# A change to a kernel

A Trainium2 kernel in raw Bass. Each change is traced through the code before it is run; then its result is given, and at the end why.

## The inputs

From the reference program:

~~~python
D_MODEL = 1024
BATCH = 1
SEQ = 256
DEPTH = 2
HEAD_DIM = 64
CONV_CH = D_MODEL // 4
FOX_HEADS = (D_MODEL // 4) // HEAD_DIM
DIL_HEADS = (D_MODEL // 2) // HEAD_DIM
FOX_W = FOX_HEADS * HEAD_DIM
DIL_W = DIL_HEADS * HEAD_DIM
CONV_K = 31
DIL_CONFIGS = ((128, 1), (512, 4), (2048, 16))
BLK = 128
ROPE_THETA = 10000.0
D_FF = 2816
ALPHA = (2 * DEPTH) ** 0.25
BETA = (8 * DEPTH) ** -0.25
LN_EPS = 1e-5
FORGET_BIAS_CENTER = 3.0
IN_WIDTHS = (CONV_CH, CONV_CH, FOX_W, FOX_W, FOX_W, FOX_HEADS, DIL_W, DIL_W, DIL_W)
IN_COLS = sum(IN_WIDTHS)
SPLIT_POINTS = tuple(int(v) for v in np.cumsum(IN_WIDTHS)[:-1])
kernel_name = "hymba_style_conv_fox_dilated_deepnorm"
_drawn_inputs = setup_inputs
def setup_inputs(seed: int = 0) -> dict:
    key = jax.random.key(seed)
    ks = jax.random.split(key, 12)
    f32 = jnp.float32
    x = jax.random.normal(ks[0], (BATCH, SEQ, D_MODEL), f32)
    w_in = jax.random.normal(ks[1], (DEPTH, D_MODEL, IN_COLS), f32) * D_MODEL ** -0.5
    w_o = jax.random.normal(ks[2], (DEPTH, D_MODEL, D_MODEL), f32) * (D_MODEL ** -0.5) * BETA
    forget_bias = FORGET_BIAS_CENTER + 0.5 * jax.random.normal(ks[3], (DEPTH, FOX_HEADS), f32)
    conv_w = jax.random.normal(ks[4], (DEPTH, CONV_K, CONV_CH), f32) * CONV_K ** -0.5
    conv_b = 0.02 * jax.random.normal(ks[5], (DEPTH, CONV_CH), f32)
    conv_ln_g = 1.0 + 0.02 * jax.random.normal(ks[6], (DEPTH, CONV_CH), f32)
    conv_ln_b = 0.02 * jax.random.normal(ks[7], (DEPTH, CONV_CH), f32)
    ffn_w_in = jax.random.normal(ks[8], (DEPTH, 2, D_MODEL, 2 * D_FF), f32) * D_MODEL ** -0.5
    ffn_w_out = jax.random.normal(ks[9], (DEPTH, 2, D_FF, D_MODEL), f32) * (D_FF ** -0.5) * BETA
    ln_g = 1.0 + 0.02 * jax.random.normal(ks[10], (DEPTH, 3, D_MODEL), f32)
    ln_b = 0.02 * jax.random.normal(ks[11], (DEPTH, 3, D_MODEL), f32)
    return {"x": x, "w_in": w_in, "w_o": w_o, "forget_bias": forget_bias,
            "conv_w": conv_w, "conv_b": conv_b, "conv_ln_g": conv_ln_g,
            "conv_ln_b": conv_ln_b, "ffn_w_in": ffn_w_in, "ffn_w_out": ffn_w_out,
            "ln_g": ln_g, "ln_b": ln_b}
def setup_inputs(seed=0):
    import zlib
    import numpy as np
    out = dict(_drawn_inputs(seed))
    spreads = {}
    factors = {'conv_b': 8.0, 'conv_ln_g': 22.221, 'conv_ln_b': 22.446, 'forget_bias': 26.488}
    for name, (base, spread) in spreads.items():
        noise = np.random.default_rng([zlib.crc32(name.encode()), seed]).standard_normal(out[name].shape)
        drawn = base * np.exp(spread * noise) if base else spread * noise
        out[name] = __import__('jax').numpy.asarray(drawn.astype(out[name].dtype))
    for name, factor in factors.items():
        out[name] = (out[name] * factor).astype(out[name].dtype)
    return out
~~~

## The kernel

This version passes the check below. Parts that the changes do not touch are left out, as marked.

~~~python
from contextlib import ExitStack
import numpy as np
import concourse.bass as bass
from concourse import mybir
F32 = mybir.dt.float32
F32R = mybir.dt.float32r
ALU = mybir.AluOpType
ACT = mybir.ActivationFunctionType
AX = mybir.AxisListType
P = 128
SEQ, D, DEPTH = 256, 1024, 2
T = SEQ // P
KT = D // P
BANK = 512
HALVES = D // BANK
HD = 64
CONV_CH, FOX_H, DIL_H, CONV_K = 256, 4, 8, 31
CB = CONV_CH // P
D_FF = 2816
CHUNK = 256
NCH = D_FF // CHUNK
ALPHA = (2 * DEPTH) ** 0.25
SCALE = (0.5, 1.0, 0.5)
EPS = 1e-5
MASKED = -(2.0 ** 100)
COL_CONV, COL_FQK, COL_FV = 0, 512, 1024
COL_CQ = COL_FV + FOX_H * HD + FOX_H
COL_CK, COL_CV = COL_CQ + DIL_H * HD, COL_CQ + 2 * DIL_H * HD
FVF = FOX_H * HD + FOX_H
FFN_UNITS = 3 * NCH
MIX_UNITS = 15
BASE = {0: 0, 1: FFN_UNITS, 2: FFN_UNITS + MIX_UNITS}
UNITS = 2 * FFN_UNITS + MIX_UNITS
RING = 3
UNIT = 4 * BANK
SLOT = KT * FVF
assert UNITS % RING == 0 and all(b % RING == 0 for b in BASE.values()) and SLOT >= UNIT
SLOTS = [("head", 0), ("head", 1), ("head", 2), ("head", 3), ("head", 4), ("head", 5), ("fq", 0), ("fk", 0),
         ("head", 6), ("head", 7), ("conv", 0), ("head", 8), ("head", 9), ("convy", 0), ("head", 10),
         ("head", 11)]
CONV_SLOT = SLOTS.index(("conv", 0))
STEPS = len(SLOTS) + 2
HEADS = DIL_H + FOX_H
FILL = {0: [(8, 0, 0), (8, 0, 1)], 1: [(8, 1, 0)], 2: [(8, 1, 1), (9, 0, 0)], 3: [(9, 0, 1)],
# ... lines 45 to 48 left out
TAIL = [(14, 0, 0), (14, 0, 1), (13, 1, 1), (14, 1, 0), (14, 1, 1)]
HI_AT = {1: 10, 3: 11, 6: 12, 10: 13, 12: 14, 15: 15}
FQK_AT = {4: 0, 5: 1}
FV_AT = {6: 0, 8: 1}
LF_STEP = 9
BEGIN_AT = {7: 0, 9: 1}
FREES_AT = {0: 7, 8: 10}
WO_KT = {11: (4, 5), 12: (6, 7), 13: (0, 1), 14: (2, 3)}
Y_KT = (4, 5, 6, 7, 2, 3)
RSTD_AT, RSTD_CONV = (0, 4, 6), 2
EARLY = P
CAUSAL = 3 * P
TAPS_AT = {}
# ... lines 62 to 80 left out
    def tri(m):
        return np.concatenate([m[0:P, 0:P], m[P:, :]], axis=1)
    le = (np.arange(P)[:, None] <= np.arange(P)[None, :]).astype(np.float32)
    after = tri((q > k).astype(np.float32))
# ... lines 85 to 87 left out
def trunk(nc, x, w_in, w_o, ffn_in, ffn_out, ln_gb, conv_wb, rows, consts, out):
    with ExitStack() as ctx:
        def sb(name, shape, dt=F32):
            return ctx.enter_context(nc.sbuf_tensor(name, shape, dt))
        def sem(name):
            return ctx.enter_context(nc.semaphore(name))
        raw = sb("raw", [P, RING, SLOT])
        w_hi = sb("w_hi", [P, RING, SLOT], F32R)
        w_lo = sb("w_lo", [P, RING, SLOT], F32R)
        xn = sb("xn", [P, T, D])
        xT_hi = sb("xT_hi", [P, KT, SEQ], F32R)
        xT_lo = sb("xT_lo", [P, KT, SEQ], F32R)
# ... lines 100 to 109 left out
        cst = sb("cst", [P, consts.shape[1]])
# ... lines 111 to 144 left out
        bank = [ctx.enter_context(nc.psum_tensor(f"bank{i}", [P, BANK], F32)) for i in range(4)]
        ybank = [ctx.enter_context(nc.psum_tensor(f"ybank{i}", [P, BANK], F32)) for i in range(4)]
# ... lines 147 to 157 left out
        def counted(name, n):
            s = sem(name)
            per[name] = n
            return s
        raw_loaded = [counted(f"raw_loaded{i}", 32 * UNITS // RING) for i in range(RING)]
        hi_done = counted("hi_done", UNITS)
        lo_done = counted("lo_done", UNITS)
        unit_used = counted("unit_used", UNITS)
        gu_done = counted("gu_done", 2 * NCH * T)
# ... lines 167 to 179 left out
        xn_ready = counted("xn_ready", 3 * T * HALVES)
        xT_psum = counted("xT_psum", 3 * T * HALVES)
        xT_hi_done = counted("xT_hi_done", 3 * T * HALVES)
        xT_ready = counted("xT_ready", 3 * T * HALVES)
# ... lines 184 to 208 left out
        yaT_hi_done = counted("yaT_hi_done", 1)
        yaT_ready = counted("yaT_ready", 1)
        s_done = counted("s_done", HEADS)
        mx_ready = counted("mx_ready", HEADS)
        exp_done = counted("exp_done", HEADS)
        rden_done = counted("rden_done", HEADS)
        p_ready = counted("p_ready", HEADS)
        pT_psum = counted("pT_psum", HEADS)
        pT_ready = counted("pT_ready", HEADS)
        pv_done = counted("pv_done", HEADS)
        y_hi_done = counted("y_hi_done", HEADS // 2)
        y_ready = counted("y_ready", HEADS // 2)
        x0_loaded = sem("x0_loaded")
        x1_loaded = sem("x1_loaded")
        cst_loaded = sem("cst_loaded")
        tables_loaded = sem("tables_loaded")
        setup_done = sem("setup_done")
        pool_setup = sem("pool_setup")
        loads_begun = sem("loads_begun")
        stored = sem("stored")
        def count(s, l, k):
            return l * per[s.name] + k
        def unit_count(l, u):
            return l * UNITS + u + 1
        def slot_load(l, u_static, c=0):
            return (l * (UNITS // RING) + u_static // RING + c + 1) * 32
        block = ctx.enter_context(nc.Block())
        @block.sync
        def _(eng):
            w_in_v = w_in.rearrange("l (k p) n -> l p k n", p=P)
            ffn_in_v = ffn_in.rearrange("l w (k p) (g n) -> (l w) g p k n", p=P, g=2)
            ffn_out_v = ffn_out.rearrange("l w (k p) n -> (l w) p k n", p=P)
            w_o_v = w_o.rearrange("l (k p) n -> l p k n", p=P)
            ln_gb_v = ln_gb.rearrange("l j n -> (l j) n")
            def wait_apart(semaphore, value):
                eng.wait_ge(semaphore, value)
                eng.sem_inc(loads_begun, 1)
            def wait_slot(l, u):
                wait_apart(lo_done, unit_count(l, u))
            def load_ffn_in(l, w, u_static, u, half, c):
                wait_slot(l, u)
                s = u_static % RING
                for g in range(2):
                    dst = raw[:, s, 0:UNIT].rearrange("p (k g n) -> p k g n", k=4, g=2)[:, :, g, :]
                    src = ffn_in_v[bass.ds(2 * l + w, 1), g, :, 4 * half:4 * half + 4, bass.ds(c * CHUNK, CHUNK)]
                    eng.dma_start(dst, src.rearrange("a p k n -> (a p) k n")).then_inc(raw_loaded[s], 16)
            def load_ffn_out(l, w, u_static, u, c):
                wait_slot(l, u)
                s = u_static % RING
                for j in range(2):
                    dst = raw[:, s, 0:UNIT].rearrange("p (k n) -> p k n", k=2)[:, j, :]
                    src = ffn_out_v[bass.ds(2 * l + w, 1), :, bass.ds(2 * c + j, 1), :]
                    eng.dma_start(dst, src.rearrange("a p k n -> (a p) (k n)")).then_inc(raw_loaded[s], 16)
            def load_gb(l, j):
                wait_apart(xn_ready, count(xn_ready, l, 4 * j + 4))
                eng.dma_start(gb[:, :, :].rearrange("p a n -> p (a n)"),
                              ln_gb_v[bass.ds(3 * l + j, 1), :].broadcast_to([P, 2 * D])).then_inc(gb_loaded, 16)
            def ffn(l, w):
                b = BASE[2 * w]
                load_ffn_in(l, w, b, b, 0, 0)
                load_ffn_in(l, w, b + 1, b + 1, 1, 0)
                with eng.Fori(1, NCH) as c:
                    load_ffn_in(l, w, b + 2, b + 3 * c - 1, 0, c)
                    load_ffn_in(l, w, b + 3, b + 3 * c, 1, c)
                    load_ffn_out(l, w, b + 4, b + 3 * c + 1, c - 1)
                load_gb(l, 2 * w)
                load_ffn_out(l, w, b + FFN_UNITS - 1, b + FFN_UNITS - 1, NCH - 1)
            def load_unit(l, u, view, source):
                wait_slot(l, BASE[1] + u)
                k = source.shape[1] // 2
                for j in range(2):
                    eng.dma_start(view[:, j * k:j * k + k, :], source[:, j * k:j * k + k, :])\
                       .then_inc(raw_loaded[u % RING], 16)
            def mixer(l):
                w_l = w_in_v[bass.ds(l, 1)].rearrange("a p k n -> (a p) k n")
                o_l = w_o_v[bass.ds(l, 1)].rearrange("a p k n -> (a p) k n")
                for g, col in enumerate((COL_CONV, COL_CQ, COL_CK, COL_CV, COL_FQK)):
                    for half in range(2):
                        u = 2 * g + half
                        view = raw[:, u % RING, 0:UNIT].rearrange("p (k n) -> p k n", k=4)
                        load_unit(l, u, view, w_l[:, 4 * half:4 * half + 4, col:col + BANK])
                    if g == 0:
                        eng.dma_start(small[:, :], rows[bass.ds(l, 1), 0, :].broadcast_to([P, rows.shape[2]]))\
                           .then_inc(small_loaded, 16)
                        eng.dma_start(cwb[:, :, :].rearrange("p c k -> p (c k)"),
                                      conv_wb[bass.ds(l, 1)].rearrange("a p n -> (a p) n")).then_inc(small_loaded, 16)
                load_gb(l, 1)
                view = raw[:, 10 % RING, :].rearrange("p (k n) -> p k n", k=KT)
                load_unit(l, 10, view, w_l[:, :, COL_FV:COL_FV + FVF])
                for u, (k0, _) in WO_KT.items():
                    view = raw[:, u % RING, 0:UNIT].rearrange("p (k n) -> p k n", k=2)
                    load_unit(l, u, view, o_l[:, k0:k0 + 2, :])
            eng.dma_start(xn[:, 0, :], x[0:P, :]).then_inc(x0_loaded, 16)
            eng.dma_start(cst[:, 0:EARLY], consts[:, 0:EARLY]).then_inc(cst_loaded, 16)
            for l in range(DEPTH):
                ffn(l, 0)
                mixer(l)
                ffn(l, 1)
            for t in range(T):
                eng.wait_ge(xn_ready, count(xn_ready, DEPTH, HALVES * (t + 1)))
                eng.dma_start(out[t * P:(t + 1) * P, :], xn[:, t, :]).then_inc(stored, 16)
            eng.wait_ge(stored, 16 * T)
        @block.tensor
        def _(eng):
            def wait_unit(l, u):
                eng.wait_ge(lo_done, unit_count(l, u) + RING)
            def frees(first, signal):
                if signal is not None:
                    first.then_inc(signal, 1)
            def transposes(dst, blocks, last_unit=None):
                for n, blk in enumerate(blocks):
                    m = eng.transpose(dst[:, n * P:(n + 1) * P], blk, ident)
                    if n == 0:
                        frees(m, last_unit)
                return m
            def stage_x(l, j, t):
                for h in range(HALVES):
                    if t > 0:
                        eng.wait_ge(xT_ready, count(xT_ready, l, 4 * j + h + 1))
                    eng.wait_ge(xn_ready, count(xn_ready, l, 4 * j + 2 * t + h + 1))
                    blocks = [xn[:, t, (4 * h + k) * P:(4 * h + k + 1) * P] for k in range(4)]
                    transposes(bank[2 + h], blocks, unit_used if t == h == 0 else None).then_inc(xT_psum, 1)
            def open_sums():
                eng.wait_ge(zeros_ready, 1)
                for y in ybank:
                    m = eng.matmul(y[:, :], ident, hid[:, :, :].rearrange("p t n -> p (t n)"), start=True, stop=True)
                m.then_inc(sum_open, 1)
            def project(dst, slot, half, t, width=BANK, kts=4, last_unit=None, parts=("hi", "lo"),
                        ks=None, onto=False):
                wh = w_hi[:, slot, 0:kts * width].rearrange("p (k n) -> p k n", k=kts)
# ... lines 339 to 352 left out
                return m
            def first_unit(l, j, t, dst):
                n = 4 * j + 2 * t + 1
                eng.wait_ge(xT_hi_done, count(xT_hi_done, l, n))
                project(dst, 0, 0, t, parts=("hi",))
                eng.wait_ge(xT_ready, count(xT_ready, l, n))
                return project(dst, 0, 0, t, parts=("lo",))
            def out_product(slot, aT, t, ends=None, last_unit=None, halves=range(HALVES)):
                aT_hi, aT_lo = aT
                wh = w_hi[:, slot, 0:UNIT].rearrange("p (k n) -> p k n", k=2)
                wl = w_lo[:, slot, 0:UNIT].rearrange("p (k n) -> p k n", k=2)
                tok = slice(t * P, (t + 1) * P)
                for h in halves:
                    dst, cols = ybank[2 * t + h][:, :], slice(h * BANK, (h + 1) * BANK)
                    for k in range(2):
                        m = eng.matmul(dst, aT_hi[:, k, tok], wh[:, k, cols], start=False, stop=False,
                                       skip_group_check=True)
                        if h == k == 0:
                            frees(m, last_unit)
                        eng.matmul(dst, aT_hi[:, k, tok], wl[:, k, cols], start=False, stop=False,
                                   skip_group_check=True)
                        m = eng.matmul(dst, aT_lo[:, k, tok], wh[:, k, cols], start=False,
                                       stop=ends is not None and k == 1, skip_group_check=True)
                    if ends is not None:
                        m.then_inc(ends, 1)
                return m
            def hidden_T(l, f, c):
                eng.wait_ge(h_ready, count(h_ready, l, (f + 1) * T + c * T))
                transposes(bank[0], [hid[:, t, j * P:(j + 1) * P] for j in range(2) for t in range(T)])\
                    .then_inc(hT_psum, 1)
            def ffn(l, w):
                b, f = BASE[2 * w], w * NCH
                s = [(b + n) % RING for n in range(RING)]
                for t in range(T):
                    stage_x(l, 2 * w, t)
                    if t == 0:
                        if l == w == 0:
                            open_sums()
                        wait_unit(l, b)
                    m = first_unit(l, 2 * w, t, bank[t][:, :])
                    if t == 0:
                        wait_unit(l, b + 1)
                    else:
                        m.then_inc(unit_used, 1)
                    eng.wait_ge(xT_ready, count(xT_ready, l, 8 * w + 2 * t + 2))
                    project(bank[t][:, :], s[1], 1, t).then_inc(gu_done, 1)
                def gate_up(c, last_unit=None):
                    if last_unit is None:
                        eng.wait_ge(h_ready, count(h_ready, l, f * T + c * T))
                    wait_unit(l, b + 3 * c - 1)
                    project(bank[2][:, :], s[2], 0, 0, last_unit=last_unit)
                    project(bank[3][:, :], s[2], 0, 1).then_inc(unit_used, 1)
                    hidden_T(l, f, c - 1)
                    wait_unit(l, b + 3 * c)
                    for t in range(T):
                        project(bank[2 + t][:, :], s[0], 1, t).then_inc(gu_done, 1)
                    wait_unit(l, b + 3 * c + 1)
                    eng.wait_ge(hT_ready, count(hT_ready, l, f + c))
                def chunk(c, last_unit=None):
                    gate_up(c, last_unit)
                    if last_unit is not None:
                        eng.wait_ge(sum_begun, count(sum_begun, l, 8 * w + T * HALVES))
                    out_product(s[1], hT[0], 0, last_unit=unit_used)
                    out_product(s[1], hT[0], 1).then_inc(unit_used, 1)
                chunk(1, unit_used)
                with eng.Fori(2, NCH - 1) as c:
                    chunk(c)
                gate_up(NCH - 1)
                out_product(s[1], hT[0], 0, last_unit=unit_used)
                hidden_T(l, f, NCH - 1)
                out_product(s[1], hT[0], 1, halves=(0,))
                wait_unit(l, b + FFN_UNITS - 1)
                eng.wait_ge(hT_ready, count(hT_ready, l, f + NCH))
                out_product(s[2], hT[1], 0, ends=y_done)
                out_product(s[1], hT[0], 1, halves=(1,)).then_inc(unit_used, 1)
                out_product(s[2], hT[1], 1, ends=y_done)
            def score_slot(l, s):
# ... lines 430 to 474 left out
            def probs_T(l, h):
                eng.wait_ge(p_ready, count(p_ready, l, h + 1))
                if h > 0:
                    eng.wait_ge(pT_ready, count(pT_ready, l, h))
                transposes(bank[2], [prob[:, h % 2, i * P:(i + 1) * P] for i in range(3)]).then_inc(pT_psum, 1)
            def values(l, h):
# ... lines 481 to 491 left out
                eng.matmul(bank[3][r, P:SEQ], v[:, 1, n * HD:(n + 1) * HD], probT[:, h % 2, SEQ:CAUSAL],
                           start=False, stop=True).then_inc(pv_done, 1)
            def fill(l, u, t, half):
                s = u % RING
                if t == half == 0:
                    wait_unit(l, BASE[1] + u)
                if u in (8, 9):
# ... lines 499 to 503 left out
                    elif t == half == 1:
                        m.then_inc(unit_used, 1)
                elif u == 10:
                    if t == half == 0:
# ... lines 508 to 512 left out
                else:
# ... lines 514 to 523 left out
                    if u < 14 and t == half == 1:
                        m.then_inc(unit_used, 1)
            def rotated_T(l, which, last_unit):
                for n in which:
                    eng.wait_ge(rope_ready, count(rope_ready, l, n + 1))
                    if n == 1:
                        eng.wait_ge(uT_ready, count(uT_ready, l, 1))
                    if n >= 2:
                        eng.wait_ge(qkT_ready, count(qkT_ready, l, n - 1))
                    transposes(bank[3 - n % T], [qk[:, n % T, p * P:(p + 1) * P] for p in range(4)],
                               last_unit if n % T == 0 else None).then_inc(qk_psum, 1)
            def mixer(l):
                b = BASE[1]
                for t in range(T):
                    stage_x(l, 1, t)
                    if t == 0:
                        wait_unit(l, b)
                    m = first_unit(l, 1, t, bank[t][:, :])
                    if t == T - 1:
                        m.then_inc(unit_used, 1)
                    else:
                        wait_unit(l, b + 1)
                    eng.wait_ge(xT_ready, count(xT_ready, l, 4 + 2 * t + 2))
                    project(bank[t][:, :], 1, 1, t).then_inc(proj_done, 1)
                for g, dst in enumerate((ybank[0:2], ybank[2:4], bank[0:2]), 1):
                    if g == 3:
                        eng.wait_ge(u_ready, count(u_ready, l, T))
                    for half in range(2):
                        u = 2 * g + half
                        wait_unit(l, b + u)
                        for t in range(T):
                            m = project(dst[t][:, :], u % RING, half, t,
                                        last_unit=unit_used if g == 1 and half == t == 0 else None)
                            if half == 1:
                                m.then_inc(proj_done, 1)
                        if half == 0:
                            m.then_inc(unit_used, 1)
                        if g == 3 and half == 0:
                            rotated_T(l, range(2, 4), None)
                    if g == 1:
                        eng.wait_ge(u_ready, count(u_ready, l, T))
                        transposes(bank[2], [conv_u[:, t, cb * P:(cb + 1) * P] for cb in range(CB) for t in range(T)],
                                   unit_used).then_inc(uT_psum, 1)
                    elif g == 2:
                        rotated_T(l, range(2), unit_used)
                eng.wait_ge(setup_done, 3)
                for s in range(STEPS):
                    if s < len(SLOTS):
                        score_slot(l, s)
                    if 0 <= s - 1 < len(SLOTS) and SLOTS[s - 1][0] == "head":
                        probs_T(l, SLOTS[s - 1][1])
                    if 0 <= s - 2 and SLOTS[s - 2][0] == "head":
                        values(l, SLOTS[s - 2][1])
                    for part in FILL[s]:
                        fill(l, *part)
                for part in TAIL:
                    fill(l, *part)
            eng.sem_inc(unit_used, RING - 1)
            eng.wait_ge(cst_loaded, 16)
            for l in range(DEPTH):
                ffn(l, 0)
                mixer(l)
                ffn(l, 1)
        @block.scalar
        def _(eng):
            def split_hi(l, b, u, c=0):
                s = (b + u) % RING
                width = SLOT if b == BASE[1] and u == 10 and isinstance(c, int) else UNIT
                eng.wait_ge(raw_loaded[s], slot_load(l, b + u, c))
                eng.wait_ge(unit_used, unit_count(l, b + u + 3 * c))
                eng.activation(w_hi[:, s, 0:width], raw[:, s, 0:width], ACT.Copy).then_inc(hi_done, 1)
            def stage_hi(l, j, tiles):
                for t in tiles:
                    for h in range(HALVES):
                        eng.wait_ge(xT_psum, count(xT_psum, l, 4 * j + 2 * t + h + 1))
                        eng.activation(xT_hi[:, 4 * h:4 * h + 4, t * P:(t + 1) * P],
                                       bank[2 + h][:, :].rearrange("p (k n) -> p k n", k=4), ACT.Copy)\
                           .then_inc(xT_hi_done, 1)
            def begin_sum(l, j, t):
                if j == 1 and t == 0:
                    eng.wait_ge(fqk_ready, count(fqk_ready, l, T))
                elif j == 1:
                    eng.wait_ge(fv_ready, count(fv_ready, l, T))
                    eng.wait_ge(fz_ready, count(fz_ready, l, T))
                elif l == j == 0:
                    eng.wait_ge(sum_open, 1)
                for h in range(HALVES):
                    eng.wait_ge(xn_ready, count(xn_ready, l, 4 * j + 2 * t + h + 1))
                    eng.activation(ybank[2 * t + h][:, :], xn[:, t, h * BANK:(h + 1) * BANK], ACT.Copy,
                                   scale=ALPHA / SCALE[j]).then_inc(sum_begun, 1)
            def silu(l, f, c, t, b0=2):
                eng.wait_ge(gu_done, count(gu_done, l, f * T + t + 1 + c * T))
                eng.activation(gate[:, t, :], bank[b0 + t][:, 0:CHUNK], ACT.Silu).then_inc(gate_ready, 1)
            def hidden_hi(l, f, c, buf=0):
                eng.wait_ge(hT_psum, count(hT_psum, l, f + 1 + c))
                eng.activation(hT[buf][0], bank[0][:, :].rearrange("p (k n) -> p k n", k=2), ACT.Copy)\
                   .then_inc(hT_hi_done, 1)
            def ffn(l, w):
                b, f = BASE[2 * w], w * NCH
                first, last = l == w == 0, l == DEPTH - 1 and w == 1
                if first:
                    split_hi(l, b, 0)
                stage_hi(l, 2 * w, (0,))
                if first:
                    split_hi(l, b, 1)
                split_hi(l, b, 2)
                stage_hi(l, 2 * w, (1,))
                silu(l, f, 0, 0, 0)
                split_hi(l, b, 3)
                silu(l, f, 0, 1, 0)
                split_hi(l, b, 4)
                for t in range(T):
                    begin_sum(l, 2 * w, t)
                def chunk(c):
                    hidden_hi(l, f, c - 1)
                    split_hi(l, b, 2, c)
                    silu(l, f, c, 0)
                    silu(l, f, c, 1)
                with eng.Fori(1, NCH - 1) as c:
                    chunk(c)
                    split_hi(l, b, 3, c)
                    split_hi(l, b, 4, c)
                chunk(NCH - 1)
                if not last:
                    split_hi(l, b, 3, NCH - 1)
                hidden_hi(l, f, NCH - 1, 1)
                if not last:
                    split_hi(l, b, 4, NCH - 1)
            def mixer(l):
# ... lines 653 to 667 left out
                for n in range(2 * T):
# ... lines 669 to 673 left out
                    eng.activation(dst[:, :, t * P:(t + 1) * P], bank[3 - t][:, :].rearrange("p (k n) -> p k n", k=4),
                                   ACT.Copy, scale=HD ** -0.5 if n < T else 1.0).then_inc(qkT_ready, 1)
                split_hi(l, b, 9)
                for t in range(T):
                    eng.wait_ge(proj_done, count(proj_done, l, 3 * T + t + 1))
                    eng.activation(cv[:, t, :], bank[t][:, :], ACT.Copy).then_inc(cv_ready, 1)
                for s in range(STEPS):
                    if 0 <= s - 1 < len(SLOTS) and SLOTS[s - 1][0] == "head":
                        h = SLOTS[s - 1][1]
                        eng.wait_ge(pT_psum, count(pT_psum, l, h + 1))
                        eng.activation(probT[:, h % 2, :], bank[2][:, 0:CAUSAL], ACT.Copy).then_inc(pT_ready, 1)
                    kind, h = SLOTS[s] if s < len(SLOTS) else ("none", 0)
                    sc = bank[s % 2]
# ... lines 687 to 692 left out
                    elif kind in ("fq", "fk"):
# ... lines 694 to 696 left out
                        eng.activation(dst[:, :, :], sc[:, :].rearrange("p (k n) -> p k n", k=2), ACT.Copy,
                                       scale=HD ** -0.5 if kind == "fq" else 1.0).then_inc(qkT_ready, 1)
                    elif kind == "convy":
                        eng.wait_ge(yaT_psum, count(yaT_psum, l, 1))
                        eng.activation(yT_hi[:, 0:CB, :], sc[:, :].rearrange("p (k n) -> p k n", k=CB), ACT.Copy)\
                           .then_inc(yaT_hi_done, 1)
                    if s in FQK_AT:
                        t = FQK_AT[s]
                        eng.wait_ge(proj_done, count(proj_done, l, 4 * T + t + 1))
                        eng.activation(fqk[:, t, :], ybank[t][:, :], ACT.Copy).then_inc(fqk_ready, 1)
                    if s in FV_AT:
                        t = FV_AT[s]
                        eng.wait_ge(proj_done, count(proj_done, l, 5 * T + t + 1))
                        eng.activation(fv[:, t, :], ybank[2 + t][:, 0:FOX_H * HD], ACT.Copy).then_inc(fv_ready, 1)
                    if s == LF_STEP:
                        eng.wait_ge(fe_ready, count(fe_ready, l, 1))
# ... lines 713 to 715 left out
                    if s == CONV_SLOT + 1:
                        eng.wait_ge(cln_ready, count(cln_ready, l, T))
                        eng.activation(yb[:, :, :], ya[:, :, :], ACT.Silu).then_inc(ya_ready, 1)
                    if s in BEGIN_AT:
                        begin_sum(l, 1, BEGIN_AT[s])
                    if s in HI_AT:
                        split_hi(l, b, HI_AT[s])
                    if s >= 2 and SLOTS[s - 2][0] == "head" and SLOTS[s - 2][1] % 2:
                        pair = SLOTS[s - 2][1] // 2
                        eng.wait_ge(pv_done, count(pv_done, l, 2 * pair + 2))
                        eng.activation(yT_hi[:, Y_KT[pair], :], bank[3][:, 0:SEQ], ACT.Copy).then_inc(y_hi_done, 1)
                split_hi(l, b, 16)
            eng.wait_ge(pool_setup, 1)
            eng.activation(warm[:, :], minus_half[:, :], ACT.Silu)
            for l in range(DEPTH):
                ffn(l, 0)
                mixer(l)
                ffn(l, 1)
        @block.vector
        def _(eng):
            def split_lo(l, b, u, c=0):
                s = (b + u) % RING
                width = SLOT if b == BASE[1] and u == 10 and isinstance(c, int) else UNIT
                eng.wait_ge(hi_done, count(hi_done, l, b + u + 1 + 3 * c))
                eng.tensor_tensor(w_lo[:, s, 0:width], raw[:, s, 0:width], w_hi[:, s, 0:width].bitcast(F32),
                                  ALU.subtract).then_inc(lo_done, 1)
            def stage_lo(l, j, t):
                for h in range(HALVES):
                    eng.wait_ge(xT_hi_done, count(xT_hi_done, l, 4 * j + 2 * t + h + 1))
                    part = (slice(None), slice(4 * h, 4 * h + 4), slice(t * P, (t + 1) * P))
                    eng.tensor_tensor(xT_lo[part], bank[2 + h][:, :].rearrange("p (k n) -> p k n", k=4),
                                      xT_hi[part].bitcast(F32), ALU.subtract).then_inc(xT_ready, 1)
            def wait_apart(semaphore, value, n):
                eng.wait_ge(semaphore, value)
                eng.memset(carrier[:, n:n + 1], 0.0)
            def layer_norm(l, j, next_unit):
                def step(t, k):
                    return count(ln_step, l, 5 * (T * j + t) + k)
                for t in range(T):
                    for h in range(HALVES):
                        eng.wait_ge(y_done, count(y_done, l, HALVES * (T * j + t) + h + 1))
                        eng.bn_stats(stats[:, t, h, :], ybank[2 * t + h][:, :]).then_inc(ln_step, 1)
                    wait_apart(ln_step, step(t, 2), t)
# ... lines 759 to 764 left out
                    for h in range(HALVES):
                        cols = slice(h * BANK, (h + 1) * BANK)
                        eng.scalar_tensor_tensor(xn[:, t, cols], ybank[2 * t + h][:, :], mv[:, t, 0:1], gb[:, 0, cols],
                                                 ALU.subtract, ALU.mult).then_inc(ln_step, 1)
                    eng.wait_ge(rstd_ready, count(rstd_ready, l, RSTD_AT[j] + t + 1))
                    for h in range(HALVES):
                        cols = slice(h * BANK, (h + 1) * BANK)
                        eng.wait_ge(ln_step, step(t, 4 + h))
                        eng.scalar_tensor_tensor(xn[:, t, cols], xn[:, t, cols], rstd[:, t:t + 1], gb[:, 1, cols],
                                                 ALU.mult, ALU.add).then_inc(xn_ready, 1)
                    if next_unit is not None:
                        if t == 0:
                            split_lo(l, 0, next_unit)
                        stage_lo(l, j + 1, t)
            def gated(l, f, c, t, b0=2):
                eng.wait_ge(gate_ready, count(gate_ready, l, f * T + t + 1 + c * T))
                eng.tensor_tensor(hid[:, t, :], gate[:, t, :], bank[b0 + t][:, CHUNK:2 * CHUNK], ALU.mult)\
                   .then_inc(h_ready, 1)
            def hidden_lo(l, f, c, buf=0):
                hi, lo = hT[buf]
                eng.wait_ge(hT_hi_done, count(hT_hi_done, l, f + 1 + c))
                eng.tensor_tensor(lo, bank[0][:, :].rearrange("p (k n) -> p k n", k=2), hi.bitcast(F32),
                                  ALU.subtract).then_inc(hT_ready, 1)
            def ffn(l, w):
                b, f = BASE[2 * w], w * NCH
                last = l == DEPTH - 1 and w == 1
                if l == w == 0:
                    split_lo(l, b, 0)
                    stage_lo(l, 0, 0)
                    split_lo(l, b, 1)
                    stage_lo(l, 0, 1)
                split_lo(l, b, 2)
                gated(l, f, 0, 0, 0)
                split_lo(l, b, 3)
                gated(l, f, 0, 1, 0)
                split_lo(l, b, 4)
                def chunk(c):
                    hidden_lo(l, f, c - 1)
                    split_lo(l, b, 2, c)
                    gated(l, f, c, 0)
                    gated(l, f, c, 1)
                with eng.Fori(1, NCH - 1) as c:
                    chunk(c)
                    split_lo(l, b, 3, c)
                    split_lo(l, b, 4, c)
                chunk(NCH - 1)
                hidden_lo(l, f, NCH - 1, 1)
                if not last:
                    split_lo(l, b, 3, NCH - 1)
                layer_norm(l, 2 * w, None if last else (UNITS if w else BASE[1]) + 1)
            def gated_conv_input(l, t):
                eng.wait_ge(egate_ready, count(egate_ready, l, t + 1))
                eng.tensor_tensor(conv_u[:, t, :], bank[t][:, 0:CONV_CH], egate[:, t, :], ALU.mult)\
                   .then_inc(u_ready, 1)
            def rope(l, n):
# ... lines 820 to 831 left out
                if n >= T:
                    eng.wait_ge(rope_mul, count(rope_mul, l, n + 1))
                    eng.memset(src[:, 0:FVF], 0.0).then_inc(fv_zeroed, 1)
            def taps(l, which):
                for k in which:
                    for cb in range(CB):
                        src, w = uT[:, cb, k:k + SEQ], cwb[:, cb, k:k + 1]
                        if k == 0:
                            eng.tensor_scalar(acc[:, cb, :], src, w, cwb[:, cb, CONV_K:CONV_K + 1], ALU.mult, ALU.add)\
                               .then_inc(conv_step, 1)
                        else:
                            eng.wait_ge(conv_step, count(conv_step, l, CB * (k - 1) + cb + 1))
                            eng.scalar_tensor_tensor(acc[:, cb, :], src, w, acc[:, cb, :], ALU.mult, ALU.add)\
                               .then_inc(conv_step, 1)
            def conv_norm_first(l):
                src = bank[CONV_SLOT % 2]
                eng.wait_ge(convT_psum, count(convT_psum, l, 1))
                for t in range(T):
                    eng.bn_stats(stats[:, t, 0, :], src[:, t * CONV_CH:(t + 1) * CONV_CH]).then_inc(cln_step, 1)
                for t in range(T):
                    wait_apart(cln_step, count(cln_step, l, t + 1), T + t)
                    eng.bn_aggr(mv[:, t, :], stats[:, t, 0, :]).then_inc(cln_step, 1)
                for t in range(T):
                    eng.wait_ge(cln_step, count(cln_step, l, T + t + 1))
                    eng.tensor_scalar(vareps[:, t:t + 1], mv[:, t, 1:2], EPS, None, ALU.add).then_inc(var_ready, 1)
                    eng.scalar_tensor_tensor(ya[:, t, :], src[:, t * CONV_CH:(t + 1) * CONV_CH], mv[:, t, 0:1], conv_g,
                                             ALU.subtract, ALU.mult).then_inc(cln_step, 1)
                for t in range(T):
                    eng.wait_ge(rstd_ready, count(rstd_ready, l, RSTD_CONV + t + 1))
# ... lines 861 to 863 left out
            def log_gates(l):
                eng.wait_ge(fl_ready, count(fl_ready, l, 2))
                eng.scalar_tensor_tensor(lf[:, :, :], fz[:, :, :], 0.0, fl[:, :, :], ALU.min, ALU.subtract)\
                   .then_inc(lf_ready, 1)
                eng.wait_ge(lf_ready, count(lf_ready, l, 1))
                for h in range(FOX_H):
                    for t, cols in enumerate((slice(0, P), slice(P, CAUSAL))):
                        e = eng.tensor_scalar(lg[:, h, cols], tri_after[:, cols], lf[:, t, h:h + 1], None, ALU.mult)
                e.then_inc(lg_ready, 1)
            def row_max(l, s, h):
                eng.wait_ge(s_done, count(s_done, l, h + 1))
                for t, cols in enumerate((slice(0, P), slice(P, CAUSAL))):
                    e = eng.tensor_reduce(negmax[:, h % 2, t:t + 1], bank[s % 2][:, cols], AX.X, ALU.max, negate=True)
                e.then_inc(mx_ready, 1)
            def normalise(l, h):
                eng.wait_ge(exp_done, count(exp_done, l, h + 1))
                eng.reciprocal(rden[:, h % 2, :], den[:, h % 2, :]).then_inc(rden_done, 1)
                eng.wait_ge(rden_done, count(rden_done, l, h + 1))
                for t, cols in enumerate((slice(0, P), slice(P, CAUSAL))):
                    e = eng.tensor_scalar(prob[:, h % 2, cols], prob[:, h % 2, cols], rden[:, h % 2, t:t + 1], None,
                                          ALU.mult)
                e.then_inc(p_ready, 1)
            def y_split_lo(l, s):
                if s >= 2 and SLOTS[s - 2][0] == "head" and SLOTS[s - 2][1] % 2:
                    pair = SLOTS[s - 2][1] // 2
                    eng.wait_ge(y_hi_done, count(y_hi_done, l, pair + 1))
                    eng.tensor_tensor(yT_lo[:, Y_KT[pair], :], bank[3][:, 0:SEQ], yT_hi[:, Y_KT[pair], :].bitcast(F32),
                                      ALU.subtract).then_inc(y_ready, 1)
            def mixer(l):
                b = BASE[1]
                eng.wait_ge(setup_done, 3)
                split_lo(l, b, 2)
                for t in range(T):
                    gated_conv_input(l, t)
                    split_lo(l, b, 3 + t)
                split_lo(l, b, 5)
                rope(l, 0)
                rope(l, 1)
                split_lo(l, b, 6)
                eng.wait_ge(small_loaded, count(small_loaded, l, 32))
                eng.wait_ge(uT_ready, count(uT_ready, l, 1))
                taps(l, range(1))
                taps(l, TAPS_AT["unit", 5])
                split_lo(l, b, 7)
                rope(l, 2)
                taps(l, TAPS_AT["unit", 6][:2])
                rope(l, 3)
                taps(l, TAPS_AT["unit", 6][2:])
                split_lo(l, b, 8)
                taps(l, TAPS_AT["unit", 7])
                split_lo(l, b, 9)
                for s in range(STEPS):
                    kind, h = SLOTS[s] if s < len(SLOTS) else ("none", 0)
                    if kind == "head":
                        row_max(l, s, h)
                    y_split_lo(l, s - 1)
                    step_taps = TAPS_AT.get(("step", s), ())
                    taps(l, step_taps[:1])
                    if kind == "head":
                        normalise(l, h)
                    taps(l, step_taps[1:])
                    if s in FV_AT:
                        t = FV_AT[s]
                        eng.wait_ge(fv_ready, count(fv_ready, l, t + 1))
                        eng.tensor_tensor(fz[:, t, :], ybank[2 + t][:, FOX_H * HD:FVF], fbias, ALU.add)\
                           .then_inc(fz_ready, 1)
                    if s == LF_STEP - 1:
                        eng.wait_ge(fz_ready, count(fz_ready, l, T))
                        eng.scalar_tensor_tensor(fe[:, :, :], fz[:, :, :], -1.0, fz[:, :, :], ALU.mult, ALU.min)\
                           .then_inc(fe_ready, 1)
                    if s == LF_STEP + 1:
                        log_gates(l)
                    if s == CONV_SLOT:
                        conv_norm_first(l)
                    if kind == "convy":
                        eng.wait_ge(yaT_hi_done, count(yaT_hi_done, l, 1))
                        eng.tensor_tensor(yT_lo[:, 0:CB, :], bank[s % 2][:, :].rearrange("p (k n) -> p k n", k=CB),
                                          yT_hi[:, 0:CB, :].bitcast(F32), ALU.subtract).then_inc(yaT_ready, 1)
                    if s - 1 in HI_AT:
                        split_lo(l, b, HI_AT[s - 1])
                y_split_lo(l, STEPS - 1)
                layer_norm(l, 1, BASE[2] + 1)
            eng.sem_inc(lo_done, RING)
            eng.memset(hid[:, :, :], 0.0).then_inc(zeros_ready, 1)
            eng.memset(uT[:, :, 0:CONV_K - 1], 0.0)
            for l in range(DEPTH):
                ffn(l, 0)
                mixer(l)
                ffn(l, 1)
        @block.gpsimd
        def _(eng):
            def deviations(l, base):
                for t in range(T):
                    eng.wait_ge(var_ready, count(var_ready, l, base + t + 1))
                    eng.tensor_tensor(rstd[:, t:t + 1], vareps[:, t:t + 1], minus_half[:, t:t + 1], ALU.pow)\
                       .then_inc(rstd_ready, 1)
            eng.memset(minus_half[:, :], -0.5).then_inc(pool_setup, 1)
            eng.wait_ge(pool_setup, 1)
            eng.wait_ge(x0_loaded, 16)
            eng.sem_inc(xn_ready, HALVES)
            eng.wait_ge(raw_loaded[0], 32)
            eng.dma_start(xn[:, 1, :], x[P:SEQ, :]).then_inc(x1_loaded, 16)
            eng.wait_ge(x1_loaded, 16)
            eng.sem_inc(xn_ready, HALVES)
            eng.wait_ge(raw_loaded[2], 32)
            eng.dma_start(cst[:, EARLY:], consts[:, EARLY:]).then_inc(tables_loaded, 16)
            eng.wait_ge(tables_loaded, 16)
            eng.tensor_copy(ident_r[:, :], ident).then_inc(setup_done, 1)
            eng.tensor_copy(mask_hi[:, :, :], masks.rearrange("p (m n) -> p m n", m=2)).then_inc(setup_done, 1)
            eng.wait_ge(setup_done, 2)
            eng.tensor_tensor(mask_lo[:, :], masks[:, 0:CAUSAL], mask_hi[:, 0, :].bitcast(F32), ALU.subtract)\
               .then_inc(setup_done, 1)
            for l in range(DEPTH):
                deviations(l, RSTD_AT[0])
                for n in range(2 * T):
                    eng.wait_ge(rope_mul, count(rope_mul, l, n + 1))
                    if n >= T:
                        eng.wait_ge(qk_psum, count(qk_psum, l, n - T + 1))
                    eng.tensor_tensor(qk[:, n % T, :], rope_c[:, :], rope_s[:, :], ALU.add).then_inc(rope_ready, 1)
                deviations(l, RSTD_CONV)
                deviations(l, RSTD_AT[1])
                deviations(l, RSTD_AT[2])
def kernel(**inputs):
# ... lines 987 to 1001 left out
    args = [nc.dram_tensor(k, v.shape, mybir.dt.from_np(v.dtype), kind="ExternalInput").ap() for k, v in arrays.items()]
    out = nc.dram_tensor("out_dram", (SEQ, D), F32, kind="ExternalOutput").ap()
# ... lines 1004 to 1007 left out
~~~

## The check

Each version is built for the chip and then run in the instruction-level simulator with its race detector on. The run must end, and the outputs must be finite and agree with the reference within bounds. A version can fail by a data race, a semaphore race, a deadlock, NaN or inf, wrong values, a read of memory that it has not written, or a refusal by the build. The simulator fills memory that was never written with NaN and refuses most reads of bytes that still belong to an earlier tile. The race detector takes semaphore waits and drains, with what follows from them, as order. Queue order serves between TensorE's matmuls and transposes, except in the row-tile case below; on another engine it does not order a compute instruction's write after an earlier compute instruction's read, whatever the distance. It also counts as data races, when nothing orders them, two engines on one PSUM bank and 32-partition quadrant, reads included; two matmuls from different row tiles of one tiling mode into one bank and quadrant; and two Pool instructions in which different Q7 cores both read or both write the same 16 partitions, the cores being counted from each operand's start partition. A wait on an engine's compute instruction covers its earlier compute instructions. Most reads of SBUF or PSUM bytes last written under another tensor's name are refused, padding included.

## Change 1, to the kernel above

~~~diff
--- before.py
+++ after.py
@@ -218,8 +218,10 @@
         pv_done = counted("pv_done", HEADS)
         y_hi_done = counted("y_hi_done", HEADS // 2)
         y_ready = counted("y_ready", HEADS // 2)
-        x0_loaded = sem("x0_loaded")
-        x1_loaded = sem("x1_loaded")
+        x_loaded = [sem(f"x_loaded{n}") for n in range(T * HALVES)]
+        piece_loaded = [sem(f"piece_loaded{n}") for n in range(8)]
+        piece_hi = sem("piece_hi")
+        piece_lo = sem("piece_lo")
         cst_loaded = sem("cst_loaded")
         tables_loaded = sem("tables_loaded")
         setup_done = sem("setup_done")
@@ -231,7 +233,7 @@
         def unit_count(l, u):
             return l * UNITS + u + 1
         def slot_load(l, u_static, c=0):
-            return (l * (UNITS // RING) + u_static // RING + c + 1) * 32
+            return (l * (UNITS // RING) + u_static // RING + c + 1 - (u_static % RING < 2)) * 32
         block = ctx.enter_context(nc.Block())
         @block.sync
         def _(eng):
@@ -265,8 +267,9 @@
                               ln_gb_v[bass.ds(3 * l + j, 1), :].broadcast_to([P, 2 * D])).then_inc(gb_loaded, 16)
             def ffn(l, w):
                 b = BASE[2 * w]
-                load_ffn_in(l, w, b, b, 0, 0)
-                load_ffn_in(l, w, b + 1, b + 1, 1, 0)
+                if l + w > 0:
+                    load_ffn_in(l, w, b, b, 0, 0)
+                    load_ffn_in(l, w, b + 1, b + 1, 1, 0)
                 with eng.Fori(1, NCH) as c:
                     load_ffn_in(l, w, b + 2, b + 3 * c - 1, 0, c)
                     load_ffn_in(l, w, b + 3, b + 3 * c, 1, c)
@@ -298,8 +301,19 @@
                 for u, (k0, _) in WO_KT.items():
                     view = raw[:, u % RING, 0:UNIT].rearrange("p (k n) -> p k n", k=2)
                     load_unit(l, u, view, o_l[:, k0:k0 + 2, :])
-            eng.dma_start(xn[:, 0, :], x[0:P, :]).then_inc(x0_loaded, 16)
-            eng.dma_start(cst[:, 0:EARLY], consts[:, 0:EARLY]).then_inc(cst_loaded, 16)
+            def load_x(t):
+                for h in range(HALVES):
+                    cols = slice(h * BANK, (h + 1) * BANK)
+                    eng.dma_start(xn[:, t, cols], x[t * P:(t + 1) * P, cols]).then_inc(x_loaded[2 * t + h], 16)
+            def load_pieces(u):
+                src = ffn_in[0, 0].rearrange("(k p) (g n) -> p k g n", p=P, g=2)
+                for k in range(4):
+                    dst = raw[:, u, k * BANK:(k + 1) * BANK].rearrange("p (g n) -> p g n", g=2)
+                    eng.dma_start(dst, src[:, 4 * u + k, :, 0:CHUNK]).then_inc(piece_loaded[4 * u + k], 16)
+            load_x(0)
+            load_pieces(0)
+            load_x(1)
+            load_pieces(1)
             for l in range(DEPTH):
                 ffn(l, 0)
                 mixer(l)
@@ -380,14 +394,41 @@
                 eng.wait_ge(h_ready, count(h_ready, l, (f + 1) * T + c * T))
                 transposes(bank[0], [hid[:, t, j * P:(j + 1) * P] for j in range(2) for t in range(T)])\
                     .then_inc(hT_psum, 1)
+            def wait_piece(piece, whole, u, k, first=0):
+                if k < 3:
+                    eng.wait_ge(piece, 3 * u + k + 1)
+                else:
+                    eng.wait_ge(whole, u + 1 + first)
+            def pieces(u, t):
+                tok = slice(t * P, (t + 1) * P)
+                for k in range(4):
+                    kk, cols = 4 * u + k, slice(k * BANK, (k + 1) * BANK)
+                    eng.wait_ge(xT_hi_done, 2 * t + u + 1)
+                    wait_piece(piece_hi, hi_done, u, k)
+                    eng.matmul(bank[t][:, :], xT_hi[:, kk, tok], w_hi[:, u, cols], start=kk == 0, stop=False)
+                    eng.wait_ge(xT_ready, 2 * t + u + 1)
+                    eng.matmul(bank[t][:, :], xT_lo[:, kk, tok], w_hi[:, u, cols], start=False, stop=False)
+                    wait_piece(piece_lo, lo_done, u, k, RING)
+                    m = eng.matmul(bank[t][:, :], xT_hi[:, kk, tok], w_lo[:, u, cols], start=False,
+                                   stop=kk == KT - 1)
+                return m
+            def first_pieces():
+                for t in range(T):
+                    stage_x(0, 0, t)
+                    if t == 0:
+                        open_sums()
+                    m = pieces(0, t)
+                m.then_inc(unit_used, 1)
+                for t in range(T):
+                    pieces(1, t).then_inc(gu_done, 1)
             def ffn(l, w):
                 b, f = BASE[2 * w], w * NCH
                 s = [(b + n) % RING for n in range(RING)]
-                for t in range(T):
+                if l == w == 0:
+                    first_pieces()
+                for t in range(T if l + w > 0 else 0):
                     stage_x(l, 2 * w, t)
                     if t == 0:
-                        if l == w == 0:
-                            open_sums()
                         wait_unit(l, b)
                     m = first_unit(l, 2 * w, t, bank[t][:, :])
                     if t == 0:
@@ -592,6 +633,12 @@
                 eng.wait_ge(raw_loaded[s], slot_load(l, b + u, c))
                 eng.wait_ge(unit_used, unit_count(l, b + u + 3 * c))
                 eng.activation(w_hi[:, s, 0:width], raw[:, s, 0:width], ACT.Copy).then_inc(hi_done, 1)
+            def pieces_hi(u):
+                for k in range(4):
+                    cols = slice(k * BANK, (k + 1) * BANK)
+                    eng.wait_ge(piece_loaded[4 * u + k], 16)
+                    eng.activation(w_hi[:, u, cols], raw[:, u, cols], ACT.Copy)\
+                       .then_inc(piece_hi if k < 3 else hi_done, 1)
             def stage_hi(l, j, tiles):
                 for t in tiles:
                     for h in range(HALVES):
@@ -621,13 +668,14 @@
             def ffn(l, w):
                 b, f = BASE[2 * w], w * NCH
                 first, last = l == w == 0, l == DEPTH - 1 and w == 1
-                if first:
-                    split_hi(l, b, 0)
                 stage_hi(l, 2 * w, (0,))
                 if first:
-                    split_hi(l, b, 1)
+                    pieces_hi(0)
+                    stage_hi(l, 2 * w, (1,))
+                    pieces_hi(1)
                 split_hi(l, b, 2)
-                stage_hi(l, 2 * w, (1,))
+                if not first:
+                    stage_hi(l, 2 * w, (1,))
                 silu(l, f, 0, 0, 0)
                 split_hi(l, b, 3)
                 silu(l, f, 0, 1, 0)
@@ -725,6 +773,7 @@
                         eng.wait_ge(pv_done, count(pv_done, l, 2 * pair + 2))
                         eng.activation(yT_hi[:, Y_KT[pair], :], bank[3][:, 0:SEQ], ACT.Copy).then_inc(y_hi_done, 1)
                 split_hi(l, b, 16)
+            eng.dma_start(cst[:, 0:EARLY], consts[:, 0:EARLY]).then_inc(cst_loaded, 16)
             eng.wait_ge(pool_setup, 1)
             eng.activation(warm[:, :], minus_half[:, :], ACT.Silu)
             for l in range(DEPTH):
@@ -739,6 +788,15 @@
                 eng.wait_ge(hi_done, count(hi_done, l, b + u + 1 + 3 * c))
                 eng.tensor_tensor(w_lo[:, s, 0:width], raw[:, s, 0:width], w_hi[:, s, 0:width].bitcast(F32),
                                   ALU.subtract).then_inc(lo_done, 1)
+            def pieces_lo(u):
+                for k in range(4):
+                    cols = slice(k * BANK, (k + 1) * BANK)
+                    if k < 3:
+                        eng.wait_ge(piece_hi, 3 * u + k + 1)
+                    else:
+                        eng.wait_ge(hi_done, u + 1)
+                    eng.tensor_tensor(w_lo[:, u, cols], raw[:, u, cols], w_hi[:, u, cols].bitcast(F32), ALU.subtract)\
+                       .then_inc(piece_lo if k < 3 else lo_done, 1)
             def stage_lo(l, j, t):
                 for h in range(HALVES):
                     eng.wait_ge(xT_hi_done, count(xT_hi_done, l, 4 * j + 2 * t + h + 1))
@@ -789,10 +847,10 @@
                 b, f = BASE[2 * w], w * NCH
                 last = l == DEPTH - 1 and w == 1
                 if l == w == 0:
-                    split_lo(l, b, 0)
                     stage_lo(l, 0, 0)
-                    split_lo(l, b, 1)
+                    pieces_lo(0)
                     stage_lo(l, 0, 1)
+                    pieces_lo(1)
                 split_lo(l, b, 2)
                 gated(l, f, 0, 0, 0)
                 split_lo(l, b, 3)
@@ -959,12 +1017,9 @@
                        .then_inc(rstd_ready, 1)
             eng.memset(minus_half[:, :], -0.5).then_inc(pool_setup, 1)
             eng.wait_ge(pool_setup, 1)
-            eng.wait_ge(x0_loaded, 16)
-            eng.sem_inc(xn_ready, HALVES)
-            eng.wait_ge(raw_loaded[0], 32)
-            eng.dma_start(xn[:, 1, :], x[P:SEQ, :]).then_inc(x1_loaded, 16)
-            eng.wait_ge(x1_loaded, 16)
-            eng.sem_inc(xn_ready, HALVES)
+            for n in range(T * HALVES):
+                eng.wait_ge(x_loaded[n], 16)
+                eng.sem_inc(xn_ready, 1)
             eng.wait_ge(raw_loaded[2], 32)
             eng.dma_start(cst[:, EARLY:], consts[:, EARLY:]).then_inc(tables_loaded, 16)
             eng.wait_ge(tables_loaded, 16)
~~~

### Trace

1. The diff, in order.
 - Semaphores: `x0_loaded` and `x1_loaded` go. `x_loaded[4]`, `piece_loaded[8]`, `piece_hi` and `piece_lo` arrive.
 - `slot_load`: one load fewer for slots 0 and 1.
 - Sync `ffn`: skips the loads of units 0 and 1 at l=w=0.
 - Sync start: `load_x` writes xn in quarters and `load_pieces` writes raw slots 0 and 1 in eighths. The `cst[:, 0:EARLY]` load leaves this queue.
 - Tensor: `wait_piece`, `pieces` and `first_pieces` replace the first loop, on bank[0] to bank[3].
 - Scalar: `pieces_hi`, a new order in `ffn`, and the `cst[:, 0:EARLY]` DMA.
 - Vector: `pieces_lo`, order `stage_lo`, pieces, `stage_lo`, pieces.
 - Gpsimd: four waits on `x_loaded[n]`, each with a `sem_inc(xn_ready, 1)`. The wait on `raw_loaded[0]` and the load of xn tile 1 are gone.

2. Do the slot counts still agree? Units 0 and 1 no longer add to `raw_loaded[0]` and `raw_loaded[1]`. Unit 3 gives (0 + 1 + 0 + 1 - 1)*32 = 32, its own two DMAs. In the Fori, `split_hi(l, b, 3, c)` at c=1 is unit 6: (1+1+1-1)*32 = 64, right. Unit 2 stays at 32. UNITS is 81, so layer 1 unit 0 asks (27+0+1-1)*32 = 864, which is the 27th load when the first is missing. The counts agree.

3. Piece layout. The destination `raw[:, u, k*BANK:(k+1)*BANK]` seen as (g n) is [128,2,256]. The source `src[:, 4*u + k, :, 0:CHUNK]` is [128,2,256]. The old view was "p (k g n)" with k stride 512, so the bytes match, and row block kk = 4u+k pairs with `xT_hi[:, kk, tok]`. A three-dimensional plain copy from SP is ordinary HWDGE work. Each piece has its own semaphore, awaited at 16.

4. Piece counters. `piece_hi` receives k=0..2 per unit: u=0 gives 1,2,3 and u=1 gives 4,5,6, and `3 * u + k + 1` matches. k=3 goes to `hi_done`: 1, then 2, awaited as `u + 1`. `lo_done` starts at 3 and becomes 4, then 5, awaited as `u + 1 + RING`. Sync's load of unit 3 waits for `lo_done` 4, the last vector piece of unit 0. That wait covers the earlier vector pieces, and each followed its scalar piece. Slot 0 is safely overwritten.

5. Can the new order deadlock? Tensor: stage t=0, open_sums, pieces(0,0), stage t=1, pieces(0,1), pieces(1,0), pieces(1,1). Scalar: stage_hi(0), pieces_hi(0), stage_hi(1), pieces_hi(1). Vector follows alike. pieces(0,0) needs only unit 0 and `xT_ready` 1. The t=1 transposes need `xT_ready` 1 and 2, posted before pieces_lo(0). Scalar's t=1 copy then gets `xT_psum` 3 and 4. `unit_used` starts at 2, the first transpose makes 3 (for `split_hi` of unit 2), pieces(0,1) makes 4 for unit 3, and `chunk(1, unit_used)` makes 5. No cycle.

6. PSUM. bank[0] has its start at kk=0 and its stop at kk=7; bank[1]'s group lies in another bank, so its cleared bits do not touch bank[0]. Transposes go to bank[2] and bank[3]. chunk(1) writes bank[2] without waiting for `h_ready`, but pieces(1,1) has waited for `xT_ready` 4, the vector engine's last read of bank[3], covering bank[2]. Silu of bank[t] waits for `gu_done`. Nothing opens here.

7. xn. `xn_ready` rises by one after `x_loaded[n]`, n = 2t+h, exactly the value `stage_x` asks for. Four increments in total, as before, so later counts hold.

8. The moved constants load. Who reads `cst[:, 0:EARLY]`, and is each reader ordered after it? The definition of `ident` is left out, but tensor uses it after only `eng.wait_ge(cst_loaded, 16)`, so it lies in the early columns. Tensor is covered by that wait.

9. The other reader is gpsimd: `eng.tensor_copy(ident_r[:, :], ident)`. Its waits beforehand are `pool_setup`, `x_loaded[0..3]`, `raw_loaded[2]` at 32 and `tables_loaded`. None is `cst_loaded`. Do they imply it? The x DMAs and unit 2's DMAs are issued by sync. Unit 2's load waits only for `lo_done` 3, met by the vector engine's opening `sem_inc(lo_done, RING)`. That chain passes through neither tensor nor the scalar queue. `tables_loaded` belongs to gpsimd's own DMA of the other columns.

10. Was this read ordered before? The constants DMA stood on sync's queue ahead of unit 0's and unit 2's loads, and gpsimd waited on those. The waits on those later loads of the same queue could reach back to it there. "DMA: Bandwidth & Descriptors" in the Trainium skill says that completion is not FIFO per issuing engine, so even that link was thin on the chip; for the check it must have served. Now the DMA is issued by scalar, and gpsimd waits on nothing issued by scalar, so the link is gone.

11. Could a later wait rescue it? The `setup_done` waits come after the copy. Only tensor holds `cst_loaded`, and gpsimd's first wait downstream of tensor is `var_ready`, inside `deviations`, also after the copy. The write of cst columns 0..127 and the gpsimd read stay unordered, even if the small load usually lands much earlier.

12. Weighing. Counts, layouts, piece chains and PSUM use close. The open place is the scalar-issued write of `cst[:, 0:EARLY]` against the gpsimd read of `ident`. It depends on no timing if the detector works by waits, so the forecast is a data race. The doubt left is the unseen line that defines `ident` and how the detector ordered this read before.

Verdict before the run: it fails with a data race (chance of passing: 24 in 100).

### Result

The version failed with a data race.

~~~text
RaceCondition: Single-core race (core 0)
READ(cst) without proper synchronization with prior op WRITE(cst) that updates cst_loaded to 16, but this READ only waited on cst_loaded >= 0. The prior op is SDMA packets on HWDGE queue of Activation (qActDynamicHW) engines 0,1,2,3,4,5,6,7,8,9,10,11,12,13,14,15 (#0 on engine 0).
Prior Instruction I-3440 : ACT DMACopy out=[dt.float32@cst_set:[[1728, 128], [1, 128]]] in=[dt.float32@in_consts_set:[[1728, 128], [1, 128]]] queue=qActDynamicHW mode=Copy oob_is_err=True cce_op=AluOpType.bypass single_packet=False ant_dge_precooked=True  update:S[cst_loaded]+=16
Current Instruction I-5317 :  PL TensorCopy wait:S[tables_loaded]>=16 out=[dt.float32r@ident_r_set:[[128, 128], [1, 128]]] in=[dt.float32@cst_set:[[1728, 128], [1, 128]]]  update:S[setup_done]++1
~~~

## Trying a fix

Steps 8 to 11 found this fault. The prior WRITE(cst) is the ACT DMACopy on qActDynamicHW that raises `cst_loaded` to 16. The current PL TensorCopy into `ident_r` waits for `tables_loaded` at 16, with `cst_loaded` at 0. Gpsimd must wait for that semaphore before its copy; the moved load may stay.

~~~diff
--- before.py
+++ after.py
@@ -1024,4 +1024,5 @@
             eng.dma_start(cst[:, EARLY:], consts[:, EARLY:]).then_inc(tables_loaded, 16)
             eng.wait_ge(tables_loaded, 16)
+            eng.wait_ge(cst_loaded, 16)
             eng.tensor_copy(ident_r[:, :], ident).then_inc(setup_done, 1)
             eng.tensor_copy(mask_hi[:, :, :], masks.rearrange("p (m n) -> p m n", m=2)).then_inc(setup_done, 1)
~~~

The new wait sees all 16 increments of the constants DMA, so the write is ordered before the gpsimd read, and readers that wait for `setup_done` at 3 inherit that order. The scalar queue issues the DMA before any wait of its own, so no deadlock arises, and nothing else increments `cst_loaded`. Piece counts and PSUM uses close by the code. What remains is a second fault in the new startup order, or a reader of the early columns in a left-out line. Chance of passing: 87 in 100.

The patched version passed the check.

The run confirms that a wait for `cst_loaded` at 16 before the copy closes the reported race and that no second fault shows in the check; the patched version was not run on a chip. The patch cures the fault and keeps the whole change. It gives up the copy's freedom to start before the early columns have landed. The same wait could stand earlier in gpsimd's start, for instance before its own constants load.

## Why change 1 failed

The rule, from the message and the Trainium skill's DMA page, is that for a DMA on the sync or scalar queue a reader of all its bytes needs, directly or through a chain, the full count of its completion semaphore or that of a later DMA on the same queue that uses every engine of the first. Before the change, gpsimd's waits on later loads of sync's queue likely served for the checker. On a chip nothing guarantees now that the identity has landed before the copy, so stale values could enter `ident_r`; that they would is not run.

The trace in hindsight. Steps 9 and 11 decided it. Step 10 is false in "even that link was thin on the chip". Both the constants load and unit 0's load span 128 partitions, so by the Trainium skill's rule each uses k = 16 engines. Each engine's semaphore write lands only after that engine's earlier writes, so the full count of the later load covers the earlier one; the non-FIFO case cited is a later load on fewer engines. Step 8 inferred the place of `ident` because its definition is left out; the message confirms that the copy reads 128 columns of `cst` that the early load writes. How the checker ordered the old read was a guess in step 10, and stays likely. The counts, pieces and banks closed in steps 2 to 7 agree with the patched version's pass.

To carry over. When a DMA moves from another issuing engine's queue to the sync or scalar queue, list every reader of its destination and check that each waits, directly or through a chain, on that DMA's own semaphore or on a later DMA of the new queue that uses every one of its engines, since a wait on loads of the old queue no longer covers it.
